# A change to a kernel

A Trainium2 kernel in raw Bass. Each change is traced through the code before it is run; then its result is given, and at the end why.

## The inputs

From the reference program:

~~~python
D_MODEL = 1024
BATCH = 1
SEQ = 1024
DEPTH = 1
DEC_BATCH = 8
DEC_SEQ = 1
PAST_LEN = 8192
PAGE_SIZE = 128
D_MIX = 2 * D_MODEL
D_LRU = D_MIX // 2
D_SSD = D_MIX - D_LRU
LRU_HEADS = 16
LRU_BS = D_LRU // LRU_HEADS
LRU_C = 8.0
SSD_HEAD_DIM = 64
SSD_HEADS = D_SSD // SSD_HEAD_DIM
SSD_GROUPS = 2
SSD_STATE = 128
SSD_CHUNK = 128
D_XBC = D_SSD + 2 * SSD_GROUPS * SSD_STATE
CONV_W = 4
D_FF = 256 * ((8 * D_MODEL // 3 + 255) // 256)
D_IN = 2 * D_LRU + D_SSD + D_XBC + SSD_HEADS
EPS = 1e-6
kernel_name = "hymba_rglru_ssd_macaron_step"
~~~

The reference program's inputs, by name, type and shape:

~~~text
x_prompt: float32 [1, 1024, 1024]
x_sample: float32 [8, 1, 1024]
state_lru_conv: float32 [1, 8, 3, 1024]
state_lru_h: float32 [1, 8, 1024]
state_ssd_conv: float32 [1, 8, 3, 1536]
state_ssd_h: float32 [1, 8, 16, 64, 128]
ffn1_norm: float32 [1, 1024]
ffn1_w_gate: float32 [1, 1024, 2816]
ffn1_w_up: float32 [1, 1024, 2816]
ffn1_w_down: float32 [1, 2816, 1024]
mix_norm: float32 [1, 1024]
w_in: float32 [1, 1024, 4624]
lru_conv_w: float32 [1, 4, 1024]
lru_conv_b: float32 [1, 1024]
lru_gate_a_w: float32 [1, 16, 64, 64]
lru_gate_a_b: float32 [1, 1024]
lru_gate_x_w: float32 [1, 16, 64, 64]
lru_gate_x_b: float32 [1, 1024]
lru_lambda: float32 [1, 1024]
lru_out_norm: float32 [1, 1024]
ssd_conv_w: float32 [1, 4, 1536]
ssd_conv_b: float32 [1, 1536]
ssd_dt_bias: float32 [1, 16]
ssd_a_log: float32 [1, 16]
ssd_d: float32 [1, 16]
ssd_norm: float32 [1, 1024]
w_out: float32 [1, 2048, 1024]
ffn2_norm: float32 [1, 1024]
ffn2_w_gate: float32 [1, 1024, 2816]
ffn2_w_up: float32 [1, 1024, 2816]
ffn2_w_down: float32 [1, 2816, 1024]
final_norm: float32 [1024]
~~~

## The kernel

This version passes the check below. Parts that the changes do not touch are left out, as marked.

~~~python
from contextlib import ExitStack
import concourse.bass as bass
from concourse import mybir
F32 = mybir.dt.float32
F32R = mybir.dt.float32r
ALU = mybir.AluOpType
ACT = mybir.ActivationFunctionType
AX_X = mybir.AxisListType.X
P = 128
PROMPT, DEC = 1024, 8
T = PROMPT + DEC
CHUNKS = 3
CH = T // CHUNKS
DM, DFF = 1024, 2816
KT = DM // P
FT = DFF // P
HEADS, HD, GROUPS, NST = 16, 64, 2, 128
GH = HEADS // GROUPS
QC = 128
NCH = PROMPT // QC
XT = 12
TAPS = 4
HIST = TAPS - 1
EPS = 1e-6
LRU_C = 8.0
FFN_BLOCKS = [(0, 8), (8, 8), (16, 6)]
LAST = len(FFN_BLOCKS) - 1
WHOLE = 2
V_FFN1, V_MIX, V_FFN2, V_FINAL, V_LRU, V_SSD, V_D = (KT * n for n in range(7))
V_COLS = 7 * KT
PAR_TAP, PAR_BIAS, PAR_GA, PAR_GX, PAR_LAM, PAR_NEG = 0, 4, 5, 6, 7, 8
PARS = 9
CT = XT + KT
TOK = NCH + 1
EARLY = 2
HIGHS = {2: (), 3: (), 4: (), 5: (0, 1, 2), 6: (3, 4, 5), 7: (6, 7)}
SIDE = 512
# ... lines 38 to 40 left out
    def __init__(self):
        self.units, self.at = {}, {}
        self.taken = [0, 0]
    def unit(self, name, src, nk):
        self.units[name] = (len(self.units), src, nk)
    def take(self, name, s):
        self.at[name] = (s, self.taken[s])
        self.taken[s] += 1
    def u(self, name):
        return self.units[name][0]
def cut(x):
    return x.rearrange("p (c t) -> p c t", c=CHUNKS)
def halves(x):
    return x.rearrange("p (c t) -> p c t", c=2)
# ... lines 55 to 122 left out
def build(nc, ins, outs):
# ... lines 124 to 127 left out
    d.x_kept = nc.dram_tensor("x_kept", [P, KT, T], F32, kind="Internal").ap()
    d.z_kept = nc.dram_tensor("z_kept", [EARLY, P, T], F32, kind="Internal").ap()
    d.bc = nc.dram_tensor("bc", [DEC, 4, P], F32, kind="Internal").ap()
    d.mixed = nc.dram_tensor("mixed", [P, KT, T], F32, kind="Internal").ap()
    plan = make_plan(d)
    U, AT = plan.u, plan.at
    with ExitStack() as ctx:
        sems = {}
        def sem(name):
            sems[name] = nc.alloc_semaphore(name=name)
            return sems[name]
        def sb(name, shape, dt=F32):
            return ctx.enter_context(nc.sbuf_tensor(name, shape, dt))
        TB = 4 * T
        R0, XB, Y, TILES = 0, 16, 28, 46
        base = (nc.sbuf_base + 31) // 32 * 32
        arena = sb("arena", [P, TILES * T])
        def at(name, tile, shape, dt=F32, skip=0):
            return nc.alloc_sbuf_tensor_at(name, [P, *shape], dt, offset=base + tile * TB + 4 * skip)
        rstd = sb("rstd", [P, T])
# ... lines 148 to 152 left out
        pars = sb("pars", [P, CT, PARS])
# ... lines 154 to 161 left out
        set0 = ctx.enter_context(nc.psum_tensor("set0", [P, CHUNKS, 512], F32))
        set1 = ctx.enter_context(nc.psum_tensor("set1", [P, CHUNKS, 512], F32))
        pair = ctx.enter_context(nc.psum_tensor("pair", [P, 2, 512], F32))
        sets = (set0, set1)
        def whole(name):
            return sets[AT[name][0]][:, 0:CHUNKS, 0:CH]
# ... lines 168 to 181 left out
        acc2 = [at(f"conv_out{n}", Y + 2 + n, [T]) for n in range(2)]
        dt_rows = at("dt_rows", Y, [TOK * QC])
        soft = [at(f"soft{n}", Y + 4, [TOK * HEADS], skip=160 * n) for n in range(4)]
        bc_rows = at("bc_rows", Y + 5, [4 * P])
        state = [at(f"state{n}", Y + 14 + n, [DEC, P]) for n in range(4)]
        upd = [at(f"state_add{n}", Y + k, [DEC, P]) for n, k in enumerate((11, 7))]
        z_early = [at(f"early_z{n}", Y + 5 - n, [T]) for n in range(EARLY)]
        z_back = [at(f"z_back{n}", XB + 3 - n, [T]) for n in range(EARLY)]
        b_dec = [at(f"b_dec{g}", Y + k, [DEC, P]) for g, k in enumerate((8, 9))]
        c_dec = [at(f"c_dec{g}", Y + k, [DEC, P]) for g, k in enumerate((6, 10))]
        segr = at("seg_terms", Y, [HEADS, QC])
        lmat = [at(f"lmat{g}", Y + 2 + g, [GH, QC]) for g in range(GROUPS)]
        e2 = at("e2", Y + 4, [KT, QC])
        xdt = at("xdt", Y + 5, [HEADS, HD])
        xdd = [at(f"xdd{g}", Y + 6, [GH, HD], skip=512 * g) for g in range(GROUPS)]
        ht = at("ht", Y + 7, [HEADS, HD])
        btok = at("btok", Y + 8, [GROUPS, P])
        cb = at("cb", Y + 8, [GROUPS, QC], skip=256)
        gates = at("gates", Y + 8, [2, P], skip=512)
        gates2 = at("gates2", Y + 8, [2, P], skip=768)
        gate_a, gate_x, decay = (at(n, Y + 9 + k, [T]) for k, n in enumerate(("gate_a", "gate_x", "decay")))
        lraw, lacc = at("lru_in", Y + 12, [T]), at("lru_conv", Y + 13, [T])
        gelu, sq, sqn, tl = (at(n, Y + 14 + k, [T]) for k, n in enumerate(("gelu", "power", "square", "total_lru")))
        zt, t0, t1 = (at(n, XB + k, [T]) for k, n in enumerate(("silu_z", "total_s0", "total_s1")))
        l_hi, l_lo = at("lru_hi", Y, [KT, T], F32R), at("lru_lo", Y + 8, [KT, T], F32R)
        l_f32 = at("lru_mixed", Y + 8, [KT, T])
        s_hi, s_lo = at("ssd_hi", R0, [KT, T], F32R), at("ssd_lo", R0 + 8, [KT, T], F32R)
        f2 = Names()
        f2.tag, f2.x = "2", at("x3", XB + 4, [KT, T])
        f2.hi, f2.lo = at("x3_hi", Y, [KT, T], F32R), at("x3_lo", Y + 8, [KT, T], F32R)
        f2.hh, f2.hl = at("h3_hi", R0, [KT, T], F32R), at("h3_lo", R0 + 8, [KT, T], F32R)
        f2.tot = at("total3", XB, [T])
        f2.a = [at(f"gate3_{n}", XB + 1 + n, [T]) for n in range(2)]
        f2.c = [at("up3_0", XB + 3, [T]), at("up3_1", Y + 16, [T])]
        n_last = FFN_BLOCKS[LAST][1]
        dw_hi = [at(f"down_hi{m}", Y + m, [n_last * P], F32R) for m in range(KT)]
        dw_lo = [at(f"down_lo{m}", Y + 8 + m, [n_last * P], F32R) for m in range(KT)]
        landed = [sem(f"weights_landed{s}") for s in range(2)]
        split, used, half_done = sem("weights_split"), sem("unit_products_done"), sem("half_products_done")
        set_free = [sem(f"bank_set_read{s}") for s in range(2)]
        NORMS = ("ffn1", "mix", "lru", "ssd0", "ssd1", "ffn2", "final")
# ... lines 223 to 239 left out
        y_done_final, y_stored = sem("y_rows_ready"), sem("y_stored")
        piece_done, piece_read, root_taken = sem("piece_products_done"), sem("piece_read"), sem("piece_root_taken")
        lam_abs, lam_exp, dt_abs, dt_exp, a_exp = (sem(n) for n in ("lam_abs", "lam_exp", "dt_abs", "dt_exp", "a_exp"))
        dtw_split, dt_products, dt_turned, dt_ready, dt_wide, dec_ready = (
            sem(n) for n in ("dtw_split", "dt_products", "dt_turned", "dt_ready", "dt_wide", "dec_ready"))
        bc_turned, bc_copied, bc_stored, bc_landed = (sem(n) for n in ("bc_turned", "bc_copied", "bc_stored", "bc_landed"))
        tap0, tails, convolved, xbc_ready = (sem(n) for n in ("first_tap", "tail_kept", "convolved", "xbc_ready"))
        state_landed, state_stored = ([sem(f"state_{w}{n}") for n in range(4)] for w in ("landed", "stored"))
        small_ready, dec_terms, state_new, dec_y = (
            sem(n) for n in ("decode_scale", "decode_terms", "state_new", "dec_y"))
        segr_ready = sem("seg_terms_ready")
        x_turned, xdt_ready, b_turned, b_read, cb_ready = (
            sem(n) for n in ("x_turned", "xdt_ready", "b_turned", "b_copied", "cb_ready"))
        seg_done, lmat_exp, e2_done, e2_exp, m_ready = (
            sem(n) for n in ("seg_products", "lmat_exp", "e2_products", "e2_exp", "m_ready"))
        y_products, off_read, y_read, y_done, state_read = (
            sem(n) for n in ("y_products", "off_read", "diag_read", "y_done", "state_read"))
        skip_ready = sem("skip_ready")
        gates_landed, gate_products, gate_read = sem("gates_landed"), sem("gate_products"), sem("gate_read")
        decays, power, root_sem, gelu_done, mixed_ready, mixed_stored = (
            sem(n) for n in ("decays_ready", "power_ready", "root_ready", "gelu_ready", "mixed_ready", "mixed_stored"))
        mixed_landed = sem("mixed_landed")
        z_silu, gated, z_landed = (sem(n) for n in ("z_silu", "gated", "z_landed"))
        z_stored = [sem(f"z_stored{n}") for n in range(EARLY)]
        NH = FFN_BLOCKS[LAST][0] + FFN_BLOCKS[LAST][1]
        def sync(sp):
            def load(name):
                u, src, nk = plan.units[name]
                if u >= 2:
                    sp.wait_ge(split, u - 1)
                sp.dma_start(w_raw[u % 2][:, 0:nk * P], src).then_inc(landed[u % 2], 16)
            def x_tile(k):
                sp.dma_start(f1.x[:, k, :], d.xt[:, k, :]).then_inc(x_landed[k], 16)
            sp.dma_start(vecs[:], d.vecs).then_inc(vecs_landed, 16)
            load(("g1", 0))
            x_tile(0)
            x_tile(1)
            load(("u1", 0))
            for k in range(2, KT):
                x_tile(k)
            sp.dma_start(pars[:], d.pars).then_inc(pars_landed, 16)
            sp.dma_start(hist[:], d.hist.rearrange("p c (k b) -> p c (k b)", b=DEC)).then_inc(hist_landed, 16)
            sp.dma_start(heads[:], d.heads).then_inc(heads_landed, 16)
            sp.dma_start(dt_w[:].rearrange("p k h -> p (k h)"), d.w_dt).then_inc(dtw_landed, 16)
            sp.dma_start(lru_h0[:], d.lru_h0).then_inc(h0_landed, 16)
            sp.dma_start(d.kept_out, d.hist[:, :, DEC:]).then_inc(outputs_stored, 16)
            def ffn(tag, skip=0):
                for b, (first, n) in enumerate(FFN_BLOCKS):
                    for j in range(first, first + n):
                        if j >= skip:
                            load(("g" + tag, j))
                            load(("u" + tag, j))
                    for m in range(KT):
                        load(("d" + tag, b, m))
                        if tag == "1" and b == LAST and m >= 4:
                            keep(m - 4)
            def keep(m):
                s, n = AT["d1", LAST, m]
                sp.wait_ge(set_free[s], n + 1)
                sp.dma_start(d.x_kept[:, m, :], f1.x[:, m, :]).then_inc(x_stored, 16)
            def state_turn(t):
                sp.wait_ge(state_new, t + 1)
                sp.dma_start(d.state_out[t], state[t % 4][:]).then_inc(state_stored[t % 4], 16)
                if t < 4:
                    sp.wait_ge(state_stored[t], 16)
                    sp.wait_ge(dec_y, t + 1)
                    sp.dma_start(state[t][:], d.state_in[t + 4]).then_inc(state_landed[t], 16)
            ffn("1", 1)
            for q in range(XT):
# ... lines 309 to 316 left out
                if q == 7:
# ... lines 318 to 320 left out
                    for g in range(GROUPS):
                        for m, to in ((g, b_dec[g]), (2 + g, c_dec[g])):
                            sp.dma_start(to[:], d.bc[:, m, :].partition_broadcast(P)).then_inc(bc_landed, 16)
                if q >= 10:
                    state_turn(q - 10)
            def keep_z(t):
                sp.wait_ge(z_silu, t + 1)
                sp.dma_start(d.z_kept[t], z_early[t][:]).then_inc(z_stored[t], 16)
# ... lines 329 to 392 left out
            def split_unit(name):
                u, _, nk = plan.units[name]
                s, n = u % 2, nk * P
                if u >= 2:
                    pool.wait_ge(used, u - 1)
                pool.wait_ge(landed[s], 16 * (u // 2 + 1))
                pool.tensor_scalar(w_hi[s][:, 0:n], w_raw[s][:, 0:n], 1.0, 0.0, ALU.mult, ALU.add)
                pool.drain()
                pool.tensor_tensor(w_lo[s][:, 0:n], w_raw[s][:, 0:n], w_hi[s][:, 0:n].bitcast(F32),
                                   ALU.subtract).then_inc(split, 1)
# ... lines 403 to 411 left out
            def ffn(tag, skip=0):
                for b, (first, n) in enumerate(FFN_BLOCKS):
                    for j in range(first, first + n):
                        if j >= skip:
                            split_unit(("g" + tag, j))
                            split_unit(("u" + tag, j))
                    for m in range(WHOLE if tag == "2" and b == LAST else KT):
                        split_unit(("d" + tag, b, m))
            def split_resident(m):
                u, _, nk = plan.units["d2", LAST, m]
                n = nk * P
                pool.wait_ge(landed[u % 2], 16 * (u // 2 + 1))
                pool.tensor_scalar(dw_hi[m][:], w_raw[u % 2][:, 0:n], 1.0, 0.0, ALU.mult, ALU.add)
                pool.drain()
                pool.tensor_tensor(dw_lo[m][:], w_raw[u % 2][:, 0:n], dw_hi[m][:].bitcast(F32),
                                   ALU.subtract).then_inc(split, 1)
            ffn("1", 1)
            def seg_terms(c):
                if c:
                    pool.wait_ge(seg_done, 2 * c)
                else:
                    pool.wait_ge(dt_ready, 1)
                pool.tensor_tensor(segr[:], tri[:].unsqueeze(1).broadcast_to([P, HEADS, QC]),
                                   a_tok[:, c, :].unsqueeze(2).broadcast_to([P, HEADS, QC]), ALU.mult).then_inc(segr_ready, 1)
# ... lines 436 to 444 left out
            def total(name, k, tot):
                pool.wait_ge(squared[name], k + 1)
                pool.tensor_tensor(tot[:], tot[:], sqn[:], ALU.add).then_inc(added[name], 1)
# ... lines 448 to 476 left out
        def o_d():
            return vecs[:, V_D:V_D + KT].unsqueeze(2).broadcast_to([P, KT, QC])
        def tensor(pe):
            def bank_set(name):
                s, n = AT[name]
                if n:
                    pe.wait_ge(set_free[s], n)
                return sets[s]
            def nine(out, u, k, hi, lo, kx, first, last):
                s = u % 2
                for n, (w, x) in enumerate(((w_hi, hi), (w_hi, lo), (w_lo, hi))):
                    for c in range(CHUNKS):
                        end = pe.matmul(out[:, c, 0:CH], w[s][:, k * P:(k + 1) * P], x[:, kx, c * CH:(c + 1) * CH],
                                        start=(first and n == 0), stop=(last and n == 2))
                return end
            def products(name, hi, lo, hooks=None, ready=None, base=0):
                u, _, nk = plan.units[name]
                out = bank_set(name)
                pe.wait_ge(split, u + 1)
                for k in range(nk):
                    if hooks and k in hooks:
                        hooks[k]()
                    if ready is not None:
                        pe.wait_ge(ready, base + k + 1)
                    end = nine(out, u, k, hi, lo, k, k == 0, k == nk - 1)
                end.then_inc(used, 1)
            def sums(name, tot, adds):
                out = bank_set(("sum", name))
                pe.wait_ge(added[name], adds)
                for c in range(CHUNKS):
                    end = pe.matmul(out[:, c, 0:CH], ones[:], tot[:, c * CH:(c + 1) * CH], start=True, stop=True)
                end.then_inc(summed[name], 1)
            def ffn(f, ready, hooks):
                for b, (first, n) in enumerate(FFN_BLOCKS):
                    for j in range(first, first + n):
                        if f.tag == "1" and j == 0:
                            continue
                        products(("g" + f.tag, j), f.hi, f.lo, hooks if j == 0 else None, ready if j == 0 else None)
                        products(("u" + f.tag, j), f.hi, f.lo)
                    for m in range(WHOLE if f.tag == "2" and b == LAST else KT):
                        products(("d" + f.tag, b, m), f.hh, f.hl, ready=f.hidden if m == 0 else None, base=first)
# ... lines 518 to 520 left out
            for k in range(KT + 2):
                if k < KT:
                    pe.wait_ge(x_split, k + 1)
                    end = nine(gate, g, k, f1.hi, f1.lo, k, k == 0, k == KT - 1)
                    if k == KT - 1:
                        end.then_inc(used, 1)
                if k >= 2:
                    if k == 2:
                        pe.wait_ge(split, u + 1)
                    end = nine(up, u, k - 2, f1.hi, f1.lo, k - 2, k == 2, k == KT + 1)
            end.then_inc(used, 1)
            pe.wait_ge(consts, 1)
            sums("ffn1", f1.tot, KT - 1)
            ffn(f1, None, None)
            def dt_unit():
                out = bank_set("dt")
                pe.wait_ge(dtw_split, 1)
                for k in range(KT):
                    for rows, x in ((2 * HEADS, u_hi), (HEADS, u_lo)):
                        for c in range(CHUNKS):
                            end = pe.matmul(out[0:rows, c, 0:CH], dtw[:, k, 0:rows], x[:, k, c * CH:(c + 1) * CH],
                                            start=(k == 0 and x is u_hi), stop=(k == KT - 1 and x is u_lo))
                end.then_inc(dt_products, 1)
            def dt_turn():
                s, n = AT["dt"]
                pe.wait_ge(set_free[s], n + 1)
                pe.wait_ge(cleared, 2)
                for c in range(TOK):
                    end = pe.transpose(pair[:, 0, c * 2 * HEADS:(c + 1) * 2 * HEADS],
                                       dt_rows[0:2 * HEADS, c * QC:(c + 1) * QC], ident[0:2 * HEADS, 0:2 * HEADS])
                end.then_inc(dt_turned, 1)
            def dt_widen():
                pe.wait_ge(dt_ready, 1)
                for h in range(HEADS):
                    for n, row in enumerate((dt_tok, a_tok)):
                        to = h // 2 * 2 + n
                        pe.matmul(pair[h % 2 * HD:(h % 2 + 1) * HD, 1, to * DEC:(to + 1) * DEC],
                                  row[0:DEC, NCH, h:h + 1].broadcast_to([DEC, HD]),
                                  ident[0:DEC, 0:DEC], start=True, stop=True)
                pe.matmul(pair[:, 1, 256:256 + P], ones[:], a_tok[:, 0:NCH, :].rearrange("p c h -> p (c h)"),
                          start=True, stop=True).then_inc(dt_wide, 1)
            def bc_turn():
                pe.wait_ge(dt_abs, 1)
                pe.wait_ge(xbc_ready, 4)
                for m in range(4):
                    end = pe.transpose(pair[0:DEC, 0, m * P:(m + 1) * P], xbc[:, m, PROMPT:T], ident[:])
                end.then_inc(bc_turned, 1)
            for q in range(XT):
                hooks = {0: {6: lambda: sums("mix", f1.tot, KT - 1)}, 3: {3: dt_turn}, 4: {6: bc_turn}, 5: {5: dt_widen}}.get(q)
# ... lines 570 to 575 left out
            def slot(c):
                here = slice(c * QC, (c + 1) * QC)
                def turn():
                    if c:
                        pe.wait_ge(gate_read, 2 * c)
                    else:
                        pe.wait_ge(set_free[1], plan.before_slots[1])
                    pe.wait_ge(xbc_ready, XT)
                    for t in range(KT):
                        end = pe.transpose(set1[:, t // 4, t % 4 * P:(t % 4 + 1) * P], xbc[:, 4 + t, here], ident[:])
                    end.then_inc(x_turned, 1)
                    for g in range(GROUPS):
                        pe.transpose(set1[:, 2, g * P:(g + 1) * P], xbc[:, g, here], ident[:])
                    for g in range(GROUPS):
                        end = pe.matmul(set1[:, 2, (2 + g) * P:(3 + g) * P], xbc[:, g, here], xbc[:, 2 + g, here],
                                        start=True, stop=True)
                    end.then_inc(b_turned, 1)
                def seg(g):
                    if g:
                        pe.wait_ge(xdt_ready, c + 1)
                    else:
                        pe.wait_ge(segr_ready, c + 1)
                    for n in range(2):
                        h = g * GH + 4 * n
                        end = pe.matmul((set1 if g else pair)[:, n, :], later[:],
                                        segr[:, h:h + 4, :].rearrange("p h t -> p (h t)"), start=True, stop=True)
                    end.then_inc(seg_done, 1)
                def widen():
                    pe.wait_ge(lmat_exp, 2 * c + 1)
                    for h in range(HEADS):
                        t = h // 2
                        end = pe.matmul(pair[h % 2 * HD:(h % 2 + 1) * HD, t // 4, t % 4 * QC:(t % 4 + 1) * QC],
                                        a_tok[:, c, h:h + 1].broadcast_to([P, HD]), tri[:], start=True, stop=True)
                    end.then_inc(e2_done, 1)
                def outputs(g):
                    diag, off = (pair[:, 0, :], pair[:, 1, :]) if g else (set1[:, 2, :], set1[:, 0, :])
# ... lines 612 to 619 left out
                        pe.wait_ge(b_read, c + 1)
                        if c:
                            pe.wait_ge(state_read, 2 * c)
                    for h in range(GH):
                        pe.matmul(diag[h % 2 * HD:(h % 2 + 1) * HD, h // 2 * QC:(h // 2 + 1) * QC],
                                  xdt[:, g * GH + h, :], lmat[g][:, h, :], start=True, stop=True)
                    for t in range(GH // 2 if c else 0):
                        pe.matmul(off[:, t * QC:(t + 1) * QC],
                                  ht[:, g * GH + 2 * t:g * GH + 2 * t + 2, :].rearrange("p h c -> p (h c)"),
                                  xbc[:, 2 + g, here], start=True, stop=True)
                    pe.matmul(carry, btok[:, g, :], xdd[g][:].rearrange("p h c -> p (h c)"),
                              start=True, stop=True).then_inc(y_products, 1)
                def gate():
                    pe.wait_ge(convolved, XT + c + 1)
                    pe.wait_ge(gates_landed, 16 * (c + 1))
                    pe.wait_ge(y_done, 2 * c + 2)
                    pe.wait_ge(state_read, 2 * c + 2)
                    w = (gates, gates2)[c % 2]
                    for n in range(2):
                        pe.matmul(set1[:, 2, n * DEC:(n + 1) * DEC], w[:, n, :], lacc[:, PROMPT:T],
                                  start=True, stop=True)
                    for n, out in enumerate((set1, pair)):
                        for k in range(2):
                            end = pe.matmul(out[:, k, :], w[:, n, :], lacc[:, k * 512:(k + 1) * 512], start=True, stop=True)
                        end.then_inc(gate_products, 1)
                products(("lx", c), u_hi, u_lo, {3: turn, 4: lambda: seg(0), 6: lambda: seg(1)})
                if c:
                    widen()
                outputs(0)
                products(("ly", c), u_hi, u_lo, {3: lambda: outputs(1)})
                gate()
            for c in range(NCH):
                slot(c)
            for t in range(EARLY, KT):
                if t == EARLY + 1:
                    pe.wait_ge(gate_read, 2 * NCH)
                hooks = {4: {4: lambda: sums("lru", tl, KT - 1)}, 7: {6: lambda: sums("ssd0", t0, 3)}}.get(t)
                products(("z", t), u_hi, u_lo, hooks)
            for m in range(KT):
                products(("ol", m), l_hi, l_lo, {4: lambda: sums("ssd1", t1, 3)} if m == 3 else None,
                         l_split if m == 0 else None)
            pe.wait_ge(s_split, KT)
            for m in range(KT):
                u = plan.u(("os", m))
                pe.wait_ge(split, u + 1)
                for g in range(GROUPS):
                    out = bank_set(("os", m, g))
                    for k in range(4):
                        end = nine(out, u, 4 * g + k, s_hi, s_lo, 4 * g + k, k == 0, k == 3)
                    end.then_inc(half_done if g == 0 else used, 1)
            ffn(f2, x3_split, {6: lambda: sums("ffn2", f2.tot, KT - 1)})
            def last_sum(c):
                pe.wait_ge(added["final"], (KT - 1) * (c + 1))
                if c == 2:
                    pe.wait_ge(root_taken, 1)
                pe.matmul(pair[:, c % 2, 0:CH], ones[:], f2.tot[:, c * CH:(c + 1) * CH],
                          start=True, stop=True).then_inc(summed["final"], 1)
            for n in range(2):
                pe.wait_ge(set_free[n], plan.taken[n])
            for c in range(CHUNKS):
                here = slice(c * CH, (c + 1) * CH)
                for m in range(WHOLE, KT):
# ... lines 682 to 686 left out
                    for k in range(n_last):
                        for n, (w, x) in enumerate(((dw_hi, f2.hh), (dw_hi, f2.hl), (dw_lo, f2.hh))):
                            end = pe.matmul(bank, w[m][:, k * P:(k + 1) * P], x[:, k, here],
                                            start=(k == 0 and n == 0), stop=(k == n_last - 1 and n == 2))
                    end.then_inc(piece_done, 1)
                    if c and m == WHOLE + 1:
                        last_sum(c - 1)
            last_sum(CHUNKS - 1)
        def scalar(act):
            def square(name, k, src, f):
                if k >= 3:
                    act.wait_ge(added[name], k - 2)
                act.activation(f.c[k % 2][:] if k else f.tot[:], src, ACT.Square).then_inc(squared[name], 1)
            def freed(name):
                s, n = AT[name]
                act.wait_ge(set_free[s], n + 1)
            def root(name, to, scale):
                s, n = AT["sum", name]
                act.wait_ge(summed[name], 1)
                act.activation(cut(to[:]), whole(("sum", name)), ACT.Sqrt, bias=eps[:, 0:1], scale=scale).then_inc(set_free[s], 1)
            def take(name, to):
                s, n = AT[name]
                act.wait_ge(used, U(name) + 1)
                act.activation(cut(to[:]), whole(name), ACT.Copy).then_inc(set_free[s], 1)
            def hidden(f, j):
                first = next(a for a, n in FFN_BLOCKS if a <= j < a + n)
                if f.tag == "1" and j == 0:
                    act.wait_ge(f.scaled0, 1)
                else:
                    freed(("g" + f.tag, j))
                act.activation(f.a[j % 2][:], f.a[j % 2][:], ACT.Silu).then_inc(f.silu, 1)
                act.wait_ge(f.prod, j + 1)
                act.activation(f.hh[:, j - first, :], f.a[j % 2][:], ACT.Copy).then_inc(f.hid_hi, 1)
# ... lines 720 to 742 left out
            def first_tap(q, raw, acc):
                act.activation(acc[:], raw[:], ACT.Identity,
                               scale=pars[:, q, HIST:HIST + 1], bias=pars[:, q, PAR_BIAS:PAR_BIAS + 1]).then_inc(tap0, 1)
                act.activation(tail[:, q, :], raw[:, PROMPT - HIST:T], ACT.Copy).then_inc(tails, 1)
            def dec_copies():
                act.wait_ge(dt_wide, 1)
                wide = pair[:, 1, 0:KT * 2 * DEC].rearrange("p (t a b) -> p t a b", t=KT, a=2)
                act.activation(dec_dt[:], wide[:, :, 0, :], ACT.Copy)
                act.activation(dec_a[:], wide[:, :, 1, :], ACT.Exp)
                act.activation(cdec[:], pair[:, 1, 256:256 + P].rearrange("p (c h) -> p c h", c=NCH), ACT.Exp).then_inc(dec_ready, 1)
            def bc_copy():
                act.wait_ge(bc_turned, 1)
                act.activation(bc_rows[0:DEC, :], pair[0:DEC, 0, :], ACT.Copy).then_inc(bc_copied, 1)
            def decode_terms(t):
                g, s = t // (KT // GROUPS), t % 4
                xd = xbc[:, 4 + t, PROMPT:T]
                act.wait_ge(state_landed[s], 16 * (t // 4 + 1))
                if t == 0:
                    act.wait_ge(bc_landed, 64)
                if t >= 2:
                    act.wait_ge(dec_y, t - 1)
                for b in range(DEC):
                    act.activation(state[s][:, b, :], state[s][:, b, :], ACT.Copy, scale=dec_a[:, t, b:b + 1])
                dve_small = small[:, t % 2, :]
                act.wait_ge(small_ready, t + 1)
                for b in range(DEC):
                    last = act.activation(upd[t % 2][:, b, :], b_dec[g][:, b, :], ACT.Copy, scale=dve_small[:, b:b + 1])
                last.then_inc(dec_terms, 1)
            for q in range(XT):
                freed(("xbc", q))
# ... lines 773 to 775 left out
                act.wait_ge(convolved, q + 1)
                act.activation(xbc[:, q, :], acc2[q % 2][:], ACT.Silu).then_inc(xbc_ready, 1)
                if q == 3:
                    act.wait_ge(dt_abs, 1)
                    act.activation(soft[0][:], soft[0][:], ACT.Exp, scale=-1.0).then_inc(dt_exp, 1)
                    bc_copy()
                if q == 4:
                    dec_copies()
            for t in range(EARLY):
                if t == 0:
                    decode_terms(5)
                    decode_terms(6)
                freed(("z", t))
                act.activation(z_early[t][:], z_early[t][:], ACT.Silu).then_inc(z_silu, 1)
                if t == 0:
                    decode_terms(7)
            def lru_gates(t):
                par = pars[:, XT + t, :]
                for n, (to, bank, bias) in enumerate(((gate_a, set1, PAR_GA), (gate_x, pair, PAR_GX))):
                    act.wait_ge(gate_products, 2 * t + n + 1)
                    act.activation(halves(to[:, 0:PROMPT]), bank[:, 0:2, :], ACT.Sigmoid, bias=par[:, bias:bias + 1])
                    act.activation(to[:, PROMPT:T], set1[:, 2, n * DEC:(n + 1) * DEC], ACT.Sigmoid,
                                   bias=par[:, bias:bias + 1]).then_inc(gate_read, 1)
            def lru_decays(t):
                par = pars[:, XT + t, :]
                act.drain()
                act.activation(decay[:], gate_a[:], ACT.Exp, scale=par[:, PAR_LAM:PAR_LAM + 1])
                act.drain()
                act.activation(gate_a[:], gate_a[:], ACT.Tanh, scale=par[:, PAR_NEG:PAR_NEG + 1])
                if t:
                    act.wait_ge(mixed_stored, 16 * t)
                else:
                    act.wait_ge(state_stored[1], 32)
                act.activation(sq[:], decay[:], ACT.Square).then_inc(decays, 1)
            def lru_finish(t):
                act.wait_ge(power, t + 1)
                act.activation(sq[:], sq[:], ACT.Sqrt).then_inc(root_sem, 1)
                freed(("ly", t))
                act.activation(gelu[:], gelu[:], ACT.Gelu_apprx_tanh).then_inc(gelu_done, 1)
            def lru_square(t):
                act.wait_ge(mixed_ready, t + 1)
                if t == 0:
                    act.wait_ge(state_stored[3], 32)
                if t == 1:
                    act.wait_ge(state_stored[2], 32)
                if t >= 2:
                    act.wait_ge(added["lru"], t - 1)
                act.activation(sqn[:] if t else tl[:], sq[:], ACT.Square).then_inc(squared["lru"], 1)
            for c in range(NCH):
# ... lines 825 to 830 left out
                else:
                    act.wait_ge(dec_y, 4)
                act.dma_start((gates, gates2)[c % 2][:], d.gates[c]).then_inc(gates_landed, 16)
                act.wait_ge(b_turned, c + 1)
                act.activation(btok[:], set1[:, 2, 0:2 * P].rearrange("p (g n) -> p g n", g=2), ACT.Copy).then_inc(b_read, 1)
                for g in range(GROUPS):
                    act.wait_ge(seg_done, 2 * c + g + 1)
# ... lines 838 to 841 left out
                if c:
                    act.wait_ge(e2_done, c)
                    act.wait_ge(y_done, 2 * c)
                    if c == 1:
                        act.wait_ge(z_stored[1], 16)
                    act.activation(e2[:].rearrange("p (a t) i -> p a (t i)", a=2), pair[:], ACT.Exp).then_inc(e2_exp, 1)
                freed(("lx", c))
                first_tap(XT + c, lraw, lacc)
# ... lines 850 to 854 left out
            def z_tile(t):
                freed(("z", t))
                act.activation(zt[:], zt[:], ACT.Silu).then_inc(z_silu, 1)
            def z_square(t):
                name, k = f"ssd{t // 4}", t % 4
                act.wait_ge(gated, t + 1)
                if t:
                    act.wait_ge(added["lru"], KT - 1)
                if k >= 2:
                    act.wait_ge(added[name], k - 1)
                elif t == 5:
                    act.wait_ge(added["ssd0"], 3)
                act.activation(sqn[:] if k else (t0, t1)[t // 4][:], xbc[:, 4 + t, :], ACT.Square).then_inc(squared[name], 1)
            def lru_high(k):
                act.wait_ge(mixed_landed, 16 * KT)
                act.wait_ge(outputs_stored, 32)
                act.activation(l_hi[:, k, :], l_f32[:, k, :], ACT.Copy, scale=vecs[:, V_LRU + k:V_LRU + k + 1]).then_inc(l_hi_done, 1)
# ... lines 872 to 895 left out
            def piece_square(c, m):
# ... lines 897 to 906 left out
                to = f2.c[m % 2] if m else f2.tot
                act.activation(to[:, here], f2.x[:, m, here], ACT.Square).then_inc(squared["final"], 1)
            def piece_root(c):
                act.wait_ge(summed["final"], c + 1)
                act.activation(rstd[:, c * CH:(c + 1) * CH], pair[:, c % 2, 0:CH], ACT.Sqrt, bias=eps[:, 0:1],
                               scale=1.0 / DM).then_inc(root_taken, 1)
# ... lines 913 to 918 left out
        def vector(dve):
            def add(name, k, f):
                dve.wait_ge(squared[name], k + 1)
                if k:
                    dve.drain()
                    dve.tensor_tensor(f.tot[:], f.tot[:], f.c[k % 2][:], ALU.add).then_inc(added[name], 1)
            def reciprocal(name, to):
                s, n = AT["sum", name]
                dve.wait_ge(set_free[s], n + 1)
                dve.reciprocal(to[:], to[:])
                dve.drain()
            def scaled(name, to, by, read=None):
                s, n = AT[name]
                dve.wait_ge(used, U(name) + 1)
                return dve.tensor_tensor(cut(to), whole(name), cut(by[:]), ALU.mult).then_inc(set_free[s], 1)
            def low(lo, hi, x, gain, done, count, split_sem):
                dve.wait_ge(done, count)
                dve.scalar_tensor_tensor(lo, x, vecs[:, gain:gain + 1], hi.bitcast(F32), ALU.mult,
                                         ALU.subtract).then_inc(split_sem, 1)
# ... lines 938 to 956 left out
            def residual(f, b, m):
                name = ("d" + f.tag, b, m)
                s, n = AT[name]
                dve.wait_ge(used, U(name) + 1)
                tile = cut(f.x[:, m, :])
                dve.scalar_tensor_tensor(tile, whole(name), 0.5, tile, ALU.mult, ALU.add).then_inc(set_free[s], 1)
# ... lines 963 to 1021 left out
            def convolve(q, raw, acc):
                dve.wait_ge(tap0, q + 1)
                for k in range(HIST):
                    dve.drain()
                    n = HIST - k
                    last = dve.scalar_tensor_tensor(acc[:, n:PROMPT], raw[:, 0:PROMPT - n], pars[:, q, k:k + 1],
                                                    acc[:, n:PROMPT], ALU.mult, ALU.add)
                    if k == 0:
                        dve.tensor_tensor(acc[:, PROMPT:T], acc[:, PROMPT:T], hist_sum[:, q, :], ALU.add)
                last.then_inc(convolved, 1)
            def decode_scale(t):
                if t >= 2:
                    dve.wait_ge(dec_terms, t - 1)
                else:
                    dve.wait_ge(dec_ready, 1)
                dve.wait_ge(xbc_ready, 4 + t + 1)
                dve.tensor_tensor(small[:, t % 2, :], xbc[:, 4 + t, PROMPT:T], dec_dt[:, t, :],
                                  ALU.mult).then_inc(small_ready, 1)
# ... lines 1040 to 1053 left out
            def dt_scale():
                s, n = AT["dt"]
                dve.wait_ge(dt_products, 1)
                rows = slice(0, 2 * HEADS)
                dve.tensor_tensor(cut(dt_rows[rows, 0:T]), sets[s][rows, 0:CHUNKS, 0:CH], cut(rstd[rows, :]),
                                  ALU.mult).then_inc(set_free[s], 1)
# ... lines 1060 to 1124 left out
            def mask(c, g):
                dve.wait_ge(lmat_exp, 2 * c + g + 1)
                if c:
                    dve.wait_ge(y_products, 2 * c)
                dve.tensor_tensor(xdd[g][:], xdt[:, g * GH:(g + 1) * GH, :],
                                  lmat[g][:, :, QC - 1].unsqueeze(2).broadcast_to([P, GH, HD]), ALU.mult)
                dve.drain()
                dve.tensor_tensor(lmat[g][:], lmat[g][:], cb[:, g:g + 1, :].broadcast_to([P, GH, QC]),
                                  ALU.mult).then_inc(m_ready, 1)
            def lru_input(t):
                dve.wait_ge(gate_read, 2 * t + 2)
                dve.tensor_tensor(gate_x[:], gate_x[:], lacc[:], ALU.mult)
            def lru_power(t):
                dve.wait_ge(decays, t + 1)
                dve.scalar_tensor_tensor(sq[:], sq[:], 1.0, gate_a[:], ALU.add, ALU.mult).then_inc(power, 1)
            def lru_scan_input(t):
                dve.wait_ge(root_sem, t + 1)
                dve.wait_ge(h0_landed, 16)
                dve.tensor_tensor(gate_x[:], gate_x[:], sq[:], ALU.mult)
                dve.tensor_tensor(gate_a[:, PROMPT:T], decay[:, PROMPT:T], lru_h0[:, t, :], ALU.mult)
            def lru_scan(t):
                dve.drain()
                dve.tensor_tensor(gate_a[:, PROMPT:T], gate_a[:, PROMPT:T], gate_x[:, PROMPT:T], ALU.add)
                dve.tensor_tensor_scan(gate_a[:, 0:PROMPT], decay[:, 0:PROMPT], gate_x[:, 0:PROMPT], 0.0, ALU.mult, ALU.add)
                dve.drain()
                dve.tensor_copy(lru_h[:, t, :], gate_a[:, PROMPT - 1:T])
                dve.wait_ge(gelu_done, t + 1)
                dve.tensor_tensor(sq[:], gelu[:], gate_a[:], ALU.mult).then_inc(mixed_ready, 1)
# ... lines 1153 to 1194 left out
            def z_gate(t):
                dve.drain()
                scaled(("z", t), zt[:], rstd)
                dve.wait_ge(z_silu, t + 1)
                dve.drain()
                dve.tensor_tensor(xbc[:, 4 + t, :], xbc[:, 4 + t, :], zt[:], ALU.mult).then_inc(gated, 1)
            def lru_low(k):
                low(l_lo[:, k, :], l_hi[:, k, :], l_f32[:, k, :], V_LRU + k, l_hi_done, k + 1, l_split)
# ... lines 1203 to 1208 left out
            def ssd_low(k):
                low(s_lo[:, k, :], s_hi[:, k, :], xbc[:, 4 + k, :], V_SSD + k, s_hi_done, k + 1, s_split)
# ... lines 1211 to 1226 left out
            for m in range(KT):
                for g, (r, done) in enumerate(((t0, half_done), (t1, used))):
# ... lines 1229 to 1233 left out
                    last = dve.tensor_tensor(f2.x[:, m, :], f2.x[:, m, :], rstd[:], ALU.add)
                last.then_inc(x3_wide, 1)
                dve.drain()
                low(f2.lo[:, m, :], f2.hi[:, m, :], f2.x[:, m, :], V_FFN2 + m, x3_hi_done, m + 1, x3_split)
# ... lines 1238 to 1257 left out
            def piece_scale(c, k):
                here = slice(c * CH, (c + 1) * CH)
                if k == 0:
                    dve.wait_ge(root_taken, c + 1)
                    dve.reciprocal(rstd[:, here], rstd[:, here])
                    dve.drain()
                dve.scalar_tensor_tensor(f2.x[:, k, here], f2.x[:, k, here], vecs[:, V_FINAL + k:V_FINAL + k + 1],
                                         rstd[:, here], ALU.mult, ALU.mult).then_inc(y_done_final, 1)
# ... lines 1266 to 1279 left out
def kernel(x_prompt, x_sample, state_lru_conv, state_lru_h, state_ssd_conv, state_ssd_h,
# ... lines 1281 to 1286 left out
    from concourse.bass_utils import run_bass_kernel_spmd
    def features(v):
        v = np.asarray(v)
        v = v.reshape(v.shape[:-1] + (v.shape[-1] // P, P))
        return np.moveaxis(np.moveaxis(v, -1, 0), -1, 1)
    def tiles(w, order=None):
        w = np.asarray(w)
        k, m = w.shape[0] // P, w.shape[1] // P
        w = w.reshape(k, P, m, P).transpose(2, 1, 0, 3)
        if order is not None:
            w = w[order]
        return w.reshape(-1, P, k * P)
    def gate_up(gate, up):
        return np.stack([tiles(gate), tiles(up)], 1).reshape(2 * FT, P, DM)
    x = np.concatenate([np.asarray(x_prompt)[0], np.asarray(x_sample)[:, 0]])
    order = [32, 33, 34, 35] + list(range(24, 32)) + [n + 8 * y for n in range(8) for y in (0, 1)] + list(range(16, 24))
    w_in0 = np.asarray(w_in)[0]
    xbc_order = [8, 9, 10, 11] + list(range(8))
    conv_w = np.concatenate([features(ssd_conv_w[0])[:, xbc_order], features(lru_conv_w[0])], 1)
    conv_b = np.concatenate([features(ssd_conv_b[0])[:, xbc_order], features(lru_conv_b[0])], 1)
    pars = np.zeros((P, CT, PARS), np.float32)
    pars[:, :, 0:TAPS] = conv_w
    pars[:, :, PAR_BIAS] = conv_b
    pars[:, XT:, PAR_GA] = features(lru_gate_a_b[0])
    pars[:, XT:, PAR_GX] = features(lru_gate_x_b[0])
    pars[:, XT:, PAR_LAM] = features(lru_lambda[0])
    rows_ssd = features(state_ssd_conv[0])[:, xbc_order]
    hist = np.concatenate([rows_ssd, features(state_lru_conv[0])], 1)
    hist_in = hist.transpose(0, 1, 3, 2).reshape(P, CT, HIST * DEC)
    gates = np.zeros((KT, 2, P, P), np.float32)
    for n, g in enumerate((lru_gate_a_w, lru_gate_x_w)):
        g = np.asarray(g)[0].reshape(KT, 2, HD, HD)
        gates[:, n, 0:HD, 0:HD] = g[:, 0]
        gates[:, n, HD:P, HD:P] = g[:, 1]
    gates = gates.transpose(0, 2, 1, 3)
    d_rows = np.broadcast_to(np.asarray(ssd_d)[0][:, None], (HEADS, HD)).reshape(DM)
    vecs = np.concatenate([features(v) for v in (ffn1_norm[0], mix_norm[0], ffn2_norm[0], final_norm,
                                                 lru_out_norm[0], ssd_norm[0], d_rows)], 1)
    state = np.asarray(state_ssd_h)[0].reshape(DEC, KT, P, NST).transpose(1, 2, 0, 3)
    ins = {
        "xt": features(x),
        "vecs": vecs,
        "gate_up1": gate_up(ffn1_w_gate[0], ffn1_w_up[0]),
        "down1": tiles(ffn1_w_down[0]),
        "w_in": tiles(w_in0[:, 0:36 * P], order),
        "w_dt": w_in0[:, 36 * P:].reshape(KT, P, HEADS).transpose(1, 0, 2).reshape(P, KT * HEADS),
        "pars": pars,
        "hist": hist_in,
        "heads": np.broadcast_to(np.stack([np.asarray(ssd_dt_bias)[0], np.asarray(ssd_a_log)[0]]), (P, 2, HEADS)),
        "lru_h0": features(state_lru_h[0]),
        "state_in": state,
        "gates": gates,
        "w_out": tiles(w_out[0]),
# ... lines 1340 to 1347 left out
    in_aps = [nc.dram_tensor(n, a.shape, mybir.dt.from_np(a.dtype), kind="ExternalInput").ap() for n, a in ins.items()]
    out_aps = [nc.dram_tensor(f"out_{n}", s, F32, kind="ExternalOutput").ap() for n, s in outs.items()]
    build(nc, in_aps, out_aps)
    r = run_bass_kernel_spmd(nc, [ins], core_ids=[0]).results[0]
    y, tail, kept, lru_h, prompt_state, state_out = (np.asarray(r[f"out_{n}"]) for n in outs)
    def rows(v):
        v = np.moveaxis(np.moveaxis(v, 0, -1), 0, -2)
        return v.reshape(v.shape[:-2] + (-1,))
# ... lines 1356 to 1360 left out
    def conv_states(tail, kept):
        prompt = rows(tail[:, :, 0:HIST])
        kept = rows(kept).swapaxes(0, 1)
        return prompt[None, None], np.concatenate([kept, rows(tail[:, :, HIST:])[:, None]], 1)[None]
# ... lines 1365 to 1374 left out
~~~

## The check

Each version is built for the chip and then run in the instruction-level simulator with its race detector on. The run must end, and the outputs must be finite and agree with the reference within bounds. A version can fail by a data race, a semaphore race, a deadlock, NaN or inf, wrong values, a read of memory that it has not written, or a refusal by the build. The simulator fills memory that was never written with NaN and refuses most reads of bytes that still belong to an earlier tile.

## Change 1, to the kernel above

~~~diff
--- before.py
+++ after.py
@@ -197,8 +197,8 @@
         ht = at("ht", Y + 7, [HEADS, HD])
         btok = at("btok", Y + 8, [GROUPS, P])
         cb = at("cb", Y + 8, [GROUPS, QC], skip=256)
-        gates = at("gates", Y + 8, [2, P], skip=512)
-        gates2 = at("gates2", Y + 8, [2, P], skip=768)
+        gates = at("gates", Y + 8, [P], skip=512)
+        gates2 = at("gates2", Y + 8, [P], skip=768)
         gate_a, gate_x, decay = (at(n, Y + 9 + k, [T]) for k, n in enumerate(("gate_a", "gate_x", "decay")))
         lraw, lacc = at("lru_in", Y + 12, [T]), at("lru_conv", Y + 13, [T])
         gelu, sq, sqn, tl = (at(n, Y + 14 + k, [T]) for k, n in enumerate(("gelu", "power", "square", "total_lru")))
@@ -635,13 +635,15 @@
                     pe.wait_ge(y_done, 2 * c + 2)
                     pe.wait_ge(state_read, 2 * c + 2)
                     w = (gates, gates2)[c % 2]
-                    for n in range(2):
-                        pe.matmul(set1[:, 2, n * DEC:(n + 1) * DEC], w[:, n, :], lacc[:, PROMPT:T],
-                                  start=True, stop=True)
-                    for n, out in enumerate((set1, pair)):
-                        for k in range(2):
-                            end = pe.matmul(out[:, k, :], w[:, n, :], lacc[:, k * 512:(k + 1) * 512], start=True, stop=True)
-                        end.then_inc(gate_products, 1)
+                    h0, h1 = slice(0, HD), slice(HD, P)
+                    pe.matmul(set1[:, 2, 0:DEC], w[h0, :], lacc[h0, PROMPT:T], start=True, stop=True)
+                    for k in range(2):
+                        tokens = slice(k * 512, (k + 1) * 512)
+                        pe.matmul(pair[:, k, :], w[h1, :], lacc[h1, tokens], start=True, stop=True)
+                        end = pe.matmul(set1[:, k, :], w[h0, :], lacc[h0, tokens], start=True, stop=True)
+                    end.then_inc(gate_products, 1)
+                    pe.matmul(set1[:, 2, DEC:2 * DEC], w[h1, :], lacc[h1, PROMPT:T],
+                              start=True, stop=True).then_inc(gate_products, 1)
                 products(("lx", c), u_hi, u_lo, {3: turn, 4: lambda: seg(0), 6: lambda: seg(1)})
                 if c:
                     widen()
@@ -791,11 +793,20 @@
                     decode_terms(7)
             def lru_gates(t):
                 par = pars[:, XT + t, :]
-                for n, (to, bank, bias) in enumerate(((gate_a, set1, PAR_GA), (gate_x, pair, PAR_GX))):
-                    act.wait_ge(gate_products, 2 * t + n + 1)
-                    act.activation(halves(to[:, 0:PROMPT]), bank[:, 0:2, :], ACT.Sigmoid, bias=par[:, bias:bias + 1])
-                    act.activation(to[:, PROMPT:T], set1[:, 2, n * DEC:(n + 1) * DEC], ACT.Sigmoid,
-                                   bias=par[:, bias:bias + 1]).then_inc(gate_read, 1)
+                h0, h1 = slice(0, HD), slice(HD, P)
+                def sigmoid(to, source, at_rows, bias):
+                    return act.activation(to, source, ACT.Sigmoid, bias=par[at_rows, bias:bias + 1])
+                act.wait_ge(gate_products, 2 * t + 1)
+                for to, at_rows, bias in ((gate_a, h0, PAR_GA), (gate_x, h1, PAR_GX)):
+                    sigmoid(halves(to[h0, 0:PROMPT]), set1[at_rows, 0:2, :], at_rows, bias)
+                act.wait_ge(gate_products, 2 * t + 2)
+                for to, rows, at_rows, cols, bias in ((gate_a, h0, h0, 0, PAR_GA), (gate_x, h0, h1, 0, PAR_GX),
+                                                      (gate_a, h1, h1, DEC, PAR_GA), (gate_x, h1, h0, DEC, PAR_GX)):
+                    last = sigmoid(to[rows, PROMPT:T], set1[at_rows, 2, cols:cols + DEC], at_rows, bias)
+                last.then_inc(gate_read, 1)
+                for to, at_rows, bias in ((gate_a, h1, PAR_GA), (gate_x, h0, PAR_GX)):
+                    last = sigmoid(halves(to[h1, 0:PROMPT]), pair[at_rows, 0:2, :], at_rows, bias)
+                last.then_inc(gate_read, 1)
             def lru_decays(t):
                 par = pars[:, XT + t, :]
                 act.drain()
@@ -1308,17 +1319,14 @@
     pars[:, :, 0:TAPS] = conv_w
     pars[:, :, PAR_BIAS] = conv_b
     pars[:, XT:, PAR_GA] = features(lru_gate_a_b[0])
-    pars[:, XT:, PAR_GX] = features(lru_gate_x_b[0])
+    pars[:, XT:, PAR_GX] = np.roll(features(lru_gate_x_b[0]), HD, axis=0)
     pars[:, XT:, PAR_LAM] = features(lru_lambda[0])
     rows_ssd = features(state_ssd_conv[0])[:, xbc_order]
     hist = np.concatenate([rows_ssd, features(state_lru_conv[0])], 1)
     hist_in = hist.transpose(0, 1, 3, 2).reshape(P, CT, HIST * DEC)
-    gates = np.zeros((KT, 2, P, P), np.float32)
-    for n, g in enumerate((lru_gate_a_w, lru_gate_x_w)):
-        g = np.asarray(g)[0].reshape(KT, 2, HD, HD)
-        gates[:, n, 0:HD, 0:HD] = g[:, 0]
-        gates[:, n, HD:P, HD:P] = g[:, 1]
-    gates = gates.transpose(0, 2, 1, 3)
+    gate_a, gate_x = (np.asarray(g)[0].reshape(KT, 2, HD, HD) for g in (lru_gate_a_w, lru_gate_x_w))
+    gates = np.concatenate([np.concatenate([gate_a[:, 0], gate_x[:, 0]], 2),
+                            np.concatenate([gate_x[:, 1], gate_a[:, 1]], 2)], 1)
     d_rows = np.broadcast_to(np.asarray(ssd_d)[0][:, None], (HEADS, HD)).reshape(DM)
     vecs = np.concatenate([features(v) for v in (ffn1_norm[0], mix_norm[0], ffn2_norm[0], final_norm,
                                                  lru_out_norm[0], ssd_norm[0], d_rows)], 1)
~~~

### Trace

1. The diff by hunk.
- SBUF names: `gates` and `gates2` shrink from [2, P] to [P] floats at tile Y+8, skips 512 and 768.
- PE `gate()`: ten full-row matmuls per slot become six half-row ones. They touch set1 banks 0, 1, 2, pair banks 0, 1, and `gate_products`, two increments as before.
- ACT `lru_gates`: eight half-partition sigmoids in place of four. Buffers are `gate_a`, `gate_x`, `par`; semaphores are `gate_products` and `gate_read`.
- Host: `PAR_GX` is rolled by 64 partitions, and `gates` is packed as [KT, P, P].

The count of ten in the first draft of this step is wrong. The old loop issued 2 + 4 = 6 matmuls, so the number stays six.

2. Space and DMA. `gates` covers floats 512..639 and `gates2` 768..895 of tile Y+8, both inside the former ranges 512..767 and 768..1023. The load is `act.dma_start((gates, gates2)[c % 2][:], d.gates[c])`. The host array per c is 64 rows of [64|64] over 64 rows of [64|64], so [128, 128], which equals [P, P]. The DRAM tensor takes `a.shape`. The line that binds `d.gates` is left out. Every float of the buffer is written before `gates_landed` reaches 16(c+1), on which the PE waits. This closes.

3. What do the products mean? `w[h0, :]` has rows 0..63 = [gate_a head 0 | gate_x head 0], multiplied by `lacc[h0]`. Output partitions 0..63 are a/head 0 and 64..127 are x/head 0. `w[h1, :]` is [gate_x head 1 | gate_a head 1], so partitions 0..63 are x/head 1 and 64..127 are a/head 1. The former matrices were block diagonal with zeros elsewhere, so K=64 drops only zero terms.

4. Are the sigmoids matched? From set1 banks 0, 1: `gate_a[h0]` reads `set1[h0]` and `gate_x[h0]` reads `set1[h1]`; both right. From pair: `gate_a[h1]` reads `pair[h1]` and `gate_x[h1]` reads `pair[h0]`; both right. Decode columns 0..7 hold the h0 product: `(gate_a, h0, h0, 0)` and `(gate_x, h0, h1, 0)`. Columns 8..15 hold the h1 product: `(gate_a, h1, h1, DEC)` and `(gate_x, h1, h0, DEC)`. All four are right. Together each output covers 128 partitions and 1032 columns: h0 and h1 for 0..1023, h0 and h1 for 1024..1031.

5. Bias. `par[at_rows, ...]` is taken at the source rows. For `gate_x[h0]` that is rows 64..127. `np.roll(..., HD, axis=0)` on a [128, 8] array puts original row 0 at row 64, so rows 64..127 hold the biases of rows 0..63. `gate_x[h1]` reads rows 0..63, which hold the originals of 64..127. `gate_a` is unrolled and is always read at rows equal to its target. In the printed code `PAR_GX` is used only here; `prepare` is partly left out.

6. Legality. Both matmul operands start at partition 0 or both at 64, with 64 rows each; the Trainium skill's TensorE page allows row tiles at 0/32/64/96 matched to the operands' start. The output is 128 partitions from 0. Free size is 512 or 8 fp32, at most one bank. The ACT operands start at 0 or 64, with 64 partitions in and out. Input and output start at different partitions for four of the eight sigmoids. The Trainium skill states no rule against that, and input and bias starts agree. Dim 0 alone selects partitions in each operand, as `set1[at_rows, 0:2, :]` shows. Nothing on the page refuses it.

7. Row tiles and PSUM banks: can matmuls of tile 0 and tile 64 meet in one bank? The order for a slot is:
- M1: h0 → set1 bank 2, columns 0..7
- M2: h1 → pair 0
- M3: h0 → set1 0
- M4: h1 → pair 1
- M5: h0 → set1 1
- M6: h1 → set1 bank 2, columns 8..15

M2/M3, M3/M4, M4/M5 and M5/M6 run in different banks. The only bank shared across row tiles is set1 bank 2, M1 against M6. The Trainium skill's PSUM page warns that two row tiles in one bank × quadrant raise a collision if simultaneous. The TensorE page says matmuls start and end in program order. M3 and M5 stand between on M1's own row strip, each streaming 512 columns, so M6 starts after M5 starts, which is after M3 has streamed, which is after M1. On the chip they do not overlap. No semaphore states this order, so a detector that demands one would report it. That remains a possibility.

8. `has_written` in bank 2: M1 and M6 both start with `start=True` and accumulate nothing, so M6 clears bits, not M1's data. Good.

9. First increment. `end` after the loop is M5, set1 bank 1. At `gate_products` = 2t+1 (1 for t=0, 7 for t=3, 15 for t=7) M3 and M5 are done, and ACT reads only set1 0 and 1. Meanwhile M6 may be writing set1 bank 2: another bank, so no collision. At 2t+2, M6 is done, and so are M2 and M4 on the same strip ahead of it. ACT then reads bank 2 and pair. Each increment follows what its waiter reads.

10. `gate_read`. Two increments per slot, the first after the decode reads, the second after the pair reads. Printed waiters: `turn` with 2c, the z hook with 2·8 = 16, `lru_input` with 2t+2. All wait for the whole slot. For c=1, `turn` waits for 2, after the last pair read. No printed waiter uses an odd value.

11. Is `gate_x[h0]` written too early? It is now written after `gate_products` ≥ 2t+1 instead of 2t+2. The previous slot's last DVE readers of `gate_x` are `lru_scan`'s add and scan. `gate_a` was already written at 2t+1, and its last DVE read, `dve.tensor_tensor(sq[:], gelu[:], gate_a[:], ALU.mult)`, comes later in the DVE queue than all `gate_x` reads. Whatever orders the `gate_a` write covers `gate_x`. `lru_input` overwrites `gate_x` only after 2t+2. Closed.

12. Earlier users of the banks. Before M1 the PE waits `y_done` ≥ 2c+2 and `state_read` ≥ 2c+2; these precede every new write, including M2 to pair, which formerly came later. Since all the waits precede both, moving pair ahead gains no hazard. After M6, the next set1 write is behind `gate_read`, while `lx` uses its planned set.

13. ACT neighbours. `lru_decays` starts with `act.drain()` before reading `gate_a`, so the half writes are finished, including `gate_a[h1]`. The eight sigmoids write disjoint regions. The gate reload wait is partly left out (slot); the two increments per slot keep any full-slot threshold meaningful.

14. Weighing. Values, biases, counts and bank reads all agree. The riskiest access is M6 into set1 bank 2 after M1 from the other row tile, closed on the chip by M3 and M5 on M1's strip and in-order starts. A lesser risk is the partition shift on ACT. The forecast is that the version passes, with a bank-conflict report as the main alternative.

Verdict before the run: it passes the check (chance of passing: 77 in 100).

### Result

The version failed with a data race.

~~~text
PsumBankConflict: PSUM bank conflict (core 0): PE WRITE(set1) and the earlier PE WRITE(set1) both use PSUM bank 5, partitions 0-31, and nothing orders them: the earlier instruction is PE instruction #6039 and engine PE is only synchronized with PE instructions through #5993. PSUM collision: two Tensor Engine matmuls from different row tiles (stationary operands at SBUF partitions 0 and 64, tiling mode 64x128) write the same PSUM bank quadrant (partitions 0-127 and 0-127) without ordering. The PE array runs different row tiles of one tiling mode concurrently; on trn2 this is NRT error 1004 (PSUM_COLLISION) at 4 or more fp32 columns per matmul and silently wrong sums at 1-2 columns.
Prior Instruction I-8913 :  PE Matmult wait:S[state_read]>=2 out=[dt.float32@set1_set+1024:[[1536, 128], [1, 8]]] in=[dt.float32@lru_conv_106_set+1024:[[1032, 64], [1, 8]], dt.float32@gates_100_set:[[128, 64], [1, 128]]] start_tensor_calc=True stop_tensor_calc=True tile_size=(64, 128) tile_position=(0, 0) 
Current Instruction I-8918 :  PE Matmult out=[dt.float32@set1_set+1032:[[1536, 128], [1, 8]]] in=[dt.float32@lru_conv_106_set+67072:[[1032, 64], [1, 8]], dt.float32@gates_100_set+8192:[[128, 64], [1, 128]]] start_tensor_calc=True stop_tensor_calc=True tile_size=(64, 128) tile_position=(64, 0)  update:S[gate_products]++1
~~~

## Trying a fix

Step 7 found it: M1 is #6039 (I-8913, offset 1024, tile (0, 0)), M6 is I-8918 (offset 1032, tile (64, 0)); both write bank 5. PE is synchronized only through #5993. Waiting for M5's existing `gate_products` increment orders M6 after M1.

~~~diff
--- before.py
+++ after.py
@@ -643,4 +643,5 @@
                         end = pe.matmul(set1[:, k, :], w[h0, :], lacc[h0, tokens], start=True, stop=True)
                     end.then_inc(gate_products, 1)
+                    pe.wait_ge(gate_products, 2 * c + 1)
                     pe.matmul(set1[:, 2, DEC:2 * DEC], w[h1, :], lacc[h1, PROMPT:T],
                               start=True, stop=True).then_inc(gate_products, 1)
~~~

M5's increment brings `gate_products` to 2c+1, and PE completes in order, so M1 is finished before M6 starts. M5 needs nothing from ACT, so no deadlock arises. M6's own increment comes after the wait, and counts stay at two per slot. No other bank is written by both row tiles within the slot. The remaining risk is a second fault in ACT's shifted sigmoids or in the left-out gate reload lines; passing is likely. Chance of passing: 87 in 100.

The patched version passed the check.

The run confirms that waiting for `gate_products` at 2c + 1 satisfies the check, though the patched version was not run on a chip. The patch cures the fault and keeps the split, but M6 can no longer overlap M5; a wait on M1's own completion, through a semaphore of its own, would order less. "M5 needs nothing from ACT" is false: it stands behind `pe.wait_ge(gates_landed, 16 * (c + 1))`, whose load ACT issues. That wait already preceded M1.

## Why change 1 failed

The Trainium skill's PSUM page forbids different row tiles from accessing one bank at once, even at disjoint columns, and leaves their order to software. Before the change both small products used all 128 rows, `w[:, n, :]`: a single row tile, so queue order sufficed.

Harm to a chip is unclear (not run): the 512-column products on M1's row tile likely separate the pair, but that is an argument from timing, and no wait states the order.

The trace in hindsight. Step 7 went wrong. It found the exact pair and wrote "No semaphore states this order, so a detector that demands one would report it", then left it as a possibility. Its "On the chip they do not overlap" is likely, but no run shows it. It assumed that M6 "starts after M5 starts, which is after M3 has streamed, which is after M1" counts as order. The TensorE page says starts and ends are in program order, yet it also shows matmuls of different row tiles overlapping, with starts about 4 ns apart.

In the failing version `gate()` has all its waits before M1 and none between M1 and M6, and the check runs with a race detector, so the missing order was visible. Step 14 repeated the error with "closed on the chip by M3 and M5", which answers a timing question rather than the check's. The patched version turns that argument into a wait on M5's completion.

Of the deciding counts, six matmuls before and after in step 1 and the `gate_products` values in step 9 hold.

To carry over. When a full-row matmul is split into row tiles of one tiling mode, such as K = 64 halves at partitions 0 and 64, list every 32-partition quadrant of a PSUM bank that two of the row tiles write, disjoint columns included, and require, before the later write, an explicit drain of the PE or a wait that rests, directly or through another engine, on a completion increment of the earlier matmul or of one issued after it. Queue order and intervening matmuls without such a wait or drain do not satisfy this check.
